# A change to a kernel

A Trainium2 kernel in raw Bass. Each change is traced through the code before it is run; then its result is given, and at the end why.

## The inputs

From the reference program:

~~~python
D_MODEL = 1024
BATCH = 1
SEQ = 1024
DEPTH = 2
GRID_W = 64
CTX_LEN = 256
CHUNK = 128
A_HEADS = 4
A_HEAD_DIM = 128
A_W = A_HEADS * A_HEAD_DIM
B_GROUPS = 4
B_GROUP_DIM = 128
B_W = B_GROUPS * B_GROUP_DIM
AB_IN = 3 * A_W + 2 * B_W
AB_OUT = A_W + B_W
C_HEADS = 16
C_KV_HEADS = 4
C_GROUP = C_HEADS // C_KV_HEADS
C_HEAD_DIM = 64
C_Q_W = C_HEADS * C_HEAD_DIM
C_KV_W = C_KV_HEADS * C_HEAD_DIM
C_IN = 2 * C_Q_W + 2 * C_KV_W
WINDOW = 128
Q_BLOCK = 128
ROPE_BASE = 10000.0
NORM_EPS = 1e-6
NEG_INF = -1e30
N_EVEN = (DEPTH + 1) // 2
N_ODD = DEPTH // 2
DEPTH_2 = 1
D_MIX = D_MODEL
ATTN_WIDTH = D_MIX // 2
HEAD_DIM = 64
N_HEADS = ATTN_WIDTH // HEAD_DIM
CONV_WIDTH = D_MIX - ATTN_WIDTH
CONV_GROUPS = CONV_WIDTH // HEAD_DIM
CONV_K = 31
D_IN = 3 * ATTN_WIDTH + N_HEADS + 2 * CONV_WIDTH
D_FF = int(math.ceil((8 * D_MODEL / 3) / 256) * 256)
N_MOD = 6
EPS = 1e-6
_drawn_inputs = setup_inputs
def setup_inputs(seed=0):
    out = dict(first_inputs(seed))
    for name, value in second_inputs(seed + 1).items():
        if name != "x":
            out[name + "_2"] = value
    return out
def setup_inputs(seed=0):
    import zlib
    import numpy as np
    out = dict(_drawn_inputs(seed))
    spreads = {}
    factors = {'ctx': 4.029,
     'norm_g': 7.674,
     'ada_b': 2.875,
     'v_norm_g': 8.0,
     'spatial_b': 8.0,
     'sink_logit': 8.0,
     'final_g': 2.745,
     'conv_b_2': 40.727,
     'conv_ln_g_2': 16.024,
     'conv_ln_b_2': 64.0,
     'mix_pre_g_2': 3.199,
     'mix_post_g_2': 10.475,
     'ffn_pre_g_2': 3.107,
     'ffn_post_g_2': 12.303,
     'ada_b_2': 3.614}
    for name, (base, spread) in spreads.items():
        noise = np.random.default_rng([zlib.crc32(name.encode()), seed]).standard_normal(out[name].shape)
        drawn = base * np.exp(spread * noise) if base else spread * noise
        out[name] = __import__('jax').numpy.asarray(drawn.astype(out[name].dtype))
    for name, factor in factors.items():
        out[name] = (out[name] * factor).astype(out[name].dtype)
    return out
~~~

## The kernel

This version passes the check below. Parts that the changes do not touch are left out, as marked.

~~~python
import math
from contextlib import ExitStack
import numpy as np
import concourse.bass as bass
from concourse import mybir
F32 = mybir.dt.float32
F32R = mybir.dt.float32r
ALU = mybir.AluOpType
ACT = mybir.ActivationFunctionType
AX = mybir.AxisListType
P = 128
D = 1024
KT = D // P
T = 1024
C = 256
HALF = 512
NB_T = T // P
EPS = 1e-6
NEG = -1e30
# ... lines 20 to 49 left out
def shape_tables():
# ... lines 51 to 55 left out
        both = np.concatenate([np.cos(ang) * s, -np.sin(ang) * s], axis=1)
# ... lines 57 to 60 left out
    both = np.concatenate([np.cos(ang) * s, -np.sin(ang) * s], axis=1)
# ... lines 62 to 71 left out
    left = np.where(m >= q, 0.0, -NEG)
# ... lines 73 to 81 left out
def plan():
# ... lines 83 to 87 left out
        tl.append(dict(kind=kind, name=name, layer=layer, group=group, part=part, ws=ws, kts=kts,
                       mid=mid, last=last, h=h, **kw))
# ... lines 90 to 92 left out
        tl.append(dict(kind=kind, name=name, **kw))
    def ada_beside(*vs):
        return [(v, k, x, slot("raw", ("ada", v, k, x), None)) for v in vs for k in range(KT) for x in range(2)]
    def adav(v, n, first=KT):
# ... lines 97 to 200 left out
    def ada_pool(v, half):
        tiles = [(v, k, x, slot("raw", ("ada", v, k, x), None)) for k in range(4 * half, 4 * half + 4) for x in range(2)]
# ... lines 203 to 319 left out
    def hidden(ch, p, w, last=True, **kw):
        lin(("fi", ch, p), "fi", ch, p, w, last=last, **kw)
    def hidden_out(ch, p, w, last=True, gs=(0, 1)):
# ... lines 323 to 340 left out
    def ada_half(half):
        tiles = [(11, k, x, slot("raw", ("ada", 11, k, x), None)) for k in range(4 * half, 4 * half + 4) for x in range(2)]
# ... lines 343 to 396 left out
def program(nc, a, marks, old):
    TL, SLOTS = plan()
    ctx = ExitStack()
    with ctx:
        slab = ctx.enter_context(nc.sbuf_tensor("slab", [P, 227328 // 4], F32))
        base = [None]
        def at(name, shape, dt, off):
            return nc.alloc_sbuf_tensor_at(name, [P] + shape, dt, offset=BASE + off)
        BASE = 1152
        HREG, WREG, XREG = 0, 81920, 122880
        MREG = 163840
        HXH, HXL = at("HXH", [KT, T], F32R, HREG), at("HXL", [KT, T], F32R, HREG + 32768)
        HCH, HCL = at("HCH", [KT, C], F32R, HREG + 65536), at("HCL", [KT, C], F32R, HREG + 73728)
# ... lines 410 to 435 left out
        IDF, IDR, ONF = small("IDF", [P]), small("IDR", [P], F32R), small("ONF", [P])
        MOD = small("MOD", [12, 2, KT])
        MX, SU, RC = ([small(f"{n}{b}", [4]) for b in range(2)] for n in ("MX", "SU", "RC"))
# ... lines 439 to 445 left out
        EX = o[0]
# ... lines 447 to 469 left out
        KS, VS = at("KS", [4, T + C], F32R, XREG), at("VS", [10, 4, P], F32R, XREG + 20480)
# ... lines 471 to 474 left out
        PB = [at(f"PB{b}", [4, 642], F32, HREG + 16384 + 10272 * b) for b in range(2)]
        PTH, PTL = at("PTH", [5, HALF], F32R, HREG + 36928), at("PTL", [5, HALF], F32R, HREG + 47168)
# ... lines 477 to 482 stand in the diff
        CSUM, CRST = at("CSUM", [T], F32, M), at("CRST", [T], F32, M + 4096)
        CSQ = [at(f"CSQ{b}", [T], F32, M + 8192 + 4096 * b) for b in range(2)]
# ... lines 485 to 510 left out
        PS = ctx.enter_context(nc.psum_tensor("PS", [P, 8, HALF], F32))
# ... lines 512 to 524 left out
        def did(semaphore, *names, by=1):
            counts[semaphore.name] = counts.get(semaphore.name, 0) + by
            for n in names:
                marks[n] = (semaphore, counts[semaphore.name])
        def so_far(semaphore):
            return counts[semaphore.name]
        def upto(*name):
            return of(*name)[1]
        def of(*name):
            name = name[0] if len(name) == 1 else name
            if not old:
                return products_done, 1
            s, v = old[name]
            return semaphores[s.name], v
# ... lines 539 to 542 left out
        products_done, scalar_done = sem("products_done"), sem("scalar_done")
        vector_done, gpsimd_done = sem("vector_done"), sem("gpsimd_done")
# ... lines 545 to 561 left out
        rq_loaded, g_loaded, ot_stored, nb_loaded = (
            [sem(f"{n}{b}") for b in range(2)]
            for n in ("rq_loaded", "g_loaded", "ot_stored", "nb_loaded"))
        HOME = {e["name"]: e["home"] for e in TL if e.get("home")}
# ... lines 566 to 625 left out
        PV_LAG, OTT_AT, OTA_AT = {"c": 3, "f": 2}, {"c": 11, "f": 13}, {"c": 13, "f": 14}
        PT_RING = {"c": 5, "f": 8}
        def spread(which):
            steps = 32 if which == "c" else 16
            tiles = {}
            for z in range(steps):
                n = tcount(z + 1, which) - tcount(z, which)
                for x, u in enumerate(AT[which][n]):
                    tiles.setdefault(4 * z + u, []).append((z, x))
# ... lines 635 to 640 stand in the diff
            return max(TB[which][z, x] for x in range(tile_count(z, which)))
        def weights_of(z, i4):
            return (PB2E, PB2O)[z % 2][z // 2 % 2][i4]
        def step_at(u, at, steps):
            z = (u - at) // 4
            return z if (u - at) % 4 == 0 and 0 <= z < steps else None
# ... lines 647 to 686 left out
        cur, only = 0, None
# ... lines 688 to 728 left out
        def bank(name, b, n=HALF, p0=0, p1=P):
# ... lines 730 to 754 left out
        def x_rows(part, tb, n=1):
# ... lines 756 to 773 left out
        CO_STARTS = (131, 132)
# ... lines 775 to 779 left out
        def store_out(queue, part, tb, x, g=slice(0, 2)):
# ... lines 781 to 786 left out
        def _(sp):
            with nc.allow_non_contiguous_dma(reason="small parameters"):
                sp.dma_start(IDF[:, :], a["t_ident"]).then_inc(rows_loaded, 16)
# ... lines 790 to 824 left out
            def load_q(b):
                kv, hf = b // 2, b % 2
                if b < 2:
                    for j in range(4):
                        sp.wait_ge(q_stored[j], upto("qst", ("q", 1, "h1"), j))
                if b == 1:
                    sp.wait_ge(products_done, upto("job", ("g", 1, "h1")))
                if b >= 2:
                    sp.wait_ge(products_done, upto("sc", "c", 16 * (b - 1) - 1))
                for x in range(2):
                    for half in range(2):
                        src = QXD[x][64 * half:64 * half + 64, 2 * kv:2 * kv + 2, hf * HALF:(hf + 1) * HALF]
                        for o_ in (slice(0, 64), slice(64, P)):
                            sp.dma_start(QS[b % 2][x][o_, half:4:2, :].bitcast(F32), src).then_inc(rq_loaded[b % 2], 16)
                            did(rq_loaded[b % 2], ("rql", b), by=16)
# ... lines 840 to 846 stand in the diff
                    sp.wait_ge(vector_done, upto("XW", 1))
                    sp.wait_ge(products_done, upto("job", ("g", 1, "h1")))
                sp.dma_start(GT[b % 2][:, :, :],
                             GD[:, 2 * kv:2 * kv + 2, hf * HALF:(hf + 1) * HALF]).then_inc(g_loaded[b % 2], 16)
                did(g_loaded[b % 2], ("gl", b), by=16)
            def load_qk(hd):
# ... lines 853 to 861 left out
                for dst, src in ((QH2, QHD), (QL2, QLD), (KS2, None)):
                    for o_, kd in ((slice(0, 64), KHD), (slice(64, P), KLD)):
                        sp.dma_start(dst[b][o_, :].bitcast(F32), (kd if src is None else src)[own_, p_, :]).then_inc(qk_loaded[b], 16)
                        did(qk_loaded[b], ("qkl", hd), by=16)
            def load_nb(hd):
                if hd >= 2:
                    sp.wait_ge(vector_done, upto("mx", "f", 4 * (2 * (hd - 2) + 1) + 3))
# ... lines 869 to 898 left out
            def load_rows(n):
                if n == 1:
                    sp.wait_ge(products_done, upto("sc", "c", 111))
                else:
                    sp.wait_ge(vector_done, upto("mx", "f", 55))
                for pair in range(4 if n == 1 else 2):
                    if n == 1:
                        sp.wait_ge(ot_stored[0], upto("ost", "c", 2 * pair))
                    elif pair == 0:
                        sp.wait_ge(ot_stored[0], upto("ost", "f", 0))
                        sp.wait_ge(ot_stored[1], upto("ost", "f", 1))
                    else:
                        sp.wait_ge(ot_stored[0], upto("ost", "f", 2))
                        sp.wait_ge(ot_stored[1], upto("ost", "f", 3, 0))
# ... lines 913 to 934 stand in the diff
                if f == 8:
                    store_v()
# ... lines 937 to 944 left out
                    load_rows(2)
# ... lines 946 to 1010 left out
        def _(pool):
            g = nc.gpsimd
            def split(n):
                r, m = RPOS[n], HALF
                pool.wait_ge(raw_loaded[r], upto("raw", n))
                if SLOTS[n][1][:2] == ("b2", "f"):
# ... lines 1017 to 1019 left out
                    g.tensor_tensor(WFL[:, :], RAW[:, r, 0:8 * KT], WFH[:, :].bitcast(F32), ALU.subtract).then_inc(gpsimd_done, 1)
# ... lines 1021 to 1042 left out
                g.tensor_tensor(WL[:, sw, 0:m], raw_of(n)[:, 0:m], WH[:, sw, 0:m].bitcast(F32), ALU.subtract).then_inc(gpsimd_done, 1)
# ... lines 1044 to 1060 left out
            def ada_tile(v, k, x, n):
                acc, cond = ada_acc(v, None, x)[:, :], CS[:, k, 2:3] if v >= 6 else CS[:, k, 0:1]
                pool.wait_ge(raw_loaded[RPOS[n]], upto("raw", n))
                if k == 0:
                    g.tensor_scalar(acc, raw_of(n), cond, 0.0, ALU.mult, ALU.add).then_inc(gpsimd_done, 1)
                else:
                    pool.wait_ge(gpsimd_done, so_far(gpsimd_done))
                    tmp = ATMP[1 if v < 8 else 0 if v < 11 else 2][:, :]
                    g.tensor_scalar(tmp, raw_of(n), cond, 0.0, ALU.mult, ALU.add).then_inc(gpsimd_done, 1)
                    did(gpsimd_done, ("ada_product", v, k, x))
                    pool.wait_ge(gpsimd_done, upto("ada_product", v, k, x))
                    g.tensor_tensor(acc, tmp, acc, ALU.add).then_inc(gpsimd_done, 1)
                did(gpsimd_done, ("ada_acc", v, None, k, x), ("rawfree", n))
            def page_weights(e):
# ... lines 1075 to 1083 left out
                def low(pg, i):
# ... lines 1085 to 1088 left out
                    g.tensor_tensor(WL[:, unit_slot(u), :], src, WH[:, unit_slot(u), :].bitcast(F32), ALU.subtract).then_inc(gpsimd_done, 1)
# ... lines 1090 to 1115 left out
            for e in TL:
# ... lines 1117 to 1146 left out
                ahead = [x["ws"][-1] for x in TL[:TL.index(e)] if x.get("ws")]
# ... lines 1148 to 1153 left out
                left = list(e["ada"])
                if left:
                    done[0] = left[-1][-1] + 1
                if e["kind"] == "attc":
                    pool.wait_ge(products_done, upto("job", ("adac", 5, 1)))
                    pool.wait_ge(vector_done, upto("kr", ("q", 1, "h1"), 3))
                    pool.wait_ge(products_done, upto("job", ("g", 1, "h1")))
# ... lines 1161 to 1176 stand in the diff
                            n = (4 * (s % 2) + i4 + 1) * P
                            pool.wait_ge(vector_done, upto("rc", "f", 4 * s + i4))
                            x = weights_of(s, i4)[:, :]
                            g.tensor_scalar(x, x, RC[s % 2][:, i4:i4 + 1], 1.0, ALU.mult, ALU.mult).then_inc(gpsimd_done, 1)
                            did(gpsimd_done, ("P", "f", s, i4))
                            if left and i4 in (0, 3):
                                ada_tile(*left.pop(0))
            split_until(len(SLOTS))
        @block.tensor
        def _(pe):
            mm = nc.tensor.matmul
            def three(out, wh, wl, xh, xl, first, last, group=True):
                kw = {} if group else {"skip_group_check": True}
                mm(out, wh, xh, start=first, stop=False, **kw)
                mm(out, wh, xl, start=False, stop=False, **kw)
                return mm(out, wl, xh, start=False, stop=last, **kw)
            def stat(name, n, part):
# ... lines 1194 to 1198 left out
                mm(bank(name, 0, w), ONF[:, :], sum_of(n, part)[:, 0:w], start=True, stop=True).then_inc(products_done, 1)
                did(products_done, ("job", name))
                if n == 2:
# ... lines 1202 to 1204 left out
                    mm(bank(name, 1, w), EPSM[:, :], SUM2[part][:, 0:w], start=False, stop=True).then_inc(products_done, 1)
# ... lines 1206 to 1315 left out
            for e in TL:
# ... lines 1317 to 1477 left out
                elif kind == "dft":
                    for x, r in enumerate((e["odd"], e["odd"] + 2)):
                        for q in range(2):
                            for i in range(2):
# ... lines 1482 to 1485 left out
                                for cs in range(2):
                                    w_ = slice(cs * 256, cs * 256 + 256)
# ... lines 1488 to 1495 left out
                elif kind == "dftc":
                    pe.wait_ge(vector_done, upto("AB", 9))
                    hc = [x[:, :, :].rearrange("p k c -> p (k c)") for x in (HCH, HCL)]
                    for kt in range(2):
                        n = e["ws"][kt]
                        pe.wait_ge(gpsimd_done, upto("w", n))
                        for cs in range(2):
                            w_ = slice(cs * 256, cs * 256 + 256)
# ... lines 1504 to 1518 left out
                elif kind == "yrows":
                    ch, half = e["ch"], e["half"]
                    off = PARTS[part][0] + half * 256
                    for k in range(KT):
                        pe.wait_ge(vector_done, upto("yadd", ch - 1, k // 4, part))
                        for t2 in range(2):
                            mm(bank(name, 2 * t2 + k // 4)[:, (k % 4) * P:(k % 4 + 1) * P],
                               Y[:, k, off + t2 * P:off + (t2 + 1) * P], IDF[:, :], is_transpose=True, start=k % 4 == 0, stop=False, skip_group_check=True)
                    for t2 in range(2):
# ... lines 1528 to 1536 left out
                        did(products_done, ("rows", part, 2 * half + t2), ("job", name),
                            *[("used", n) for w_ in e["wout"] for n in w_ if half + t2 == 2])
                elif kind == "attc":
# ... lines 1540 to 1545 stand in the diff
                            pe.wait_ge(*of("free", prev[name][1]))
                        if s < 32:
                            kv, i = s // 8, s % 8
# ... lines 1549 to 1554 stand in the diff
                            p0 = 1 if i in (0, 7) else 0
                            b0 = i - 1 if i > 0 else 0
                            nblk = 3 - p0
                            A_ = PS[:, sb, (1 + p0) * P:HALF]
                            kx = KS[:, kv, b0 * P:(b0 + nblk) * P]
                            mm(A_, qh, kx, start=True, stop=False, skip_group_check=True)
                            mm(A_, ql, kx, start=False, stop=True, skip_group_check=True)
                            B_ = PS[:, sb + 1, 0:256]
                            mm(B_, qh, KS[:, kv, T:T + C], start=True, stop=False)
                            ins = mm(B_, ql, KS[:, kv, T:T + C], start=False, stop=True)
                            hd = kv * 4 + h
                            if i == 0 or (h < 2 and i in (1, 7)):
                                sink = (PS[:, sb, p0 * P + 127:p0 * P + 128] if h < 2 else PS[:, sb + 1, 256:257])
# ... lines 1568 to 1591 stand in the diff
                            did(products_done, ("tr", "c", tb))
# ... lines 1593 to 1600 stand in the diff
                    for u in range(max(tiles) + PV_LAG["f"] + 1):
                        s, i4 = u // 4, u % 4
                        if u == 6:
                            conv_sums(("cvar", "x"), 2)
                        if u == min(tiles) + PV_LAG["f"]:
                            pe.wait_ge(*of("free", prev[name][1]))
                        if s < 16:
# ... lines 1608 to 1613 left out
                            else:
                                pe.wait_ge(vector_done, upto("mx", "f", u - 2))
                            pe.wait_ge(qk_loaded[hd % 2], upto("qkl", hd))
                            q = slice(i * P, (i + 1) * P)
                            for b in range(G + 1):
                                w_ = min(n - b * HALF, HALF)
# ... lines 1620 to 1628 left out
                        for z, j in tiles.get(u - PV_LAG["f"], []):
                            tb, hd, G = TB["f"][z, j], z // 2, z % 2
                            c0 = max(0, j - 4 * G) * P
                            last = j == 4 * G + 3
# ... lines 1633 to 1636 left out
                            pe.wait_ge(vector_done, upto("ptl", "f", tb))
                            mm(PS[:, 6 + z % 2, c0:HALF], VS2[hd % 2][:, j, :], PT2H[:, tb % PT_RING["f"], c0:HALF],
                               start=j == 0, stop=False, skip_group_check=True)
                            mm(PS[:, 6 + z % 2, c0:HALF], VS2[hd % 2][:, j, :], PT2L[:, tb % PT_RING["f"], c0:HALF],
                               start=False, stop=last, skip_group_check=True).then_inc(products_done, 1)
                            did(products_done, ("pvt", "f", tb), *([("pv", "f", z)] if last else []))
                        for z, j in tiles.get(u, []):
                            tb = TB["f"][z, j]
                            if tb >= 2:
                                pe.wait_ge(vector_done, upto("ptl", "f", tb - 2))
# ... lines 1647 to 1652 left out
                        if u in WO_STARTS:
                            if u == 71:
                                pe.wait_ge(vector_done, upto("mx", "f", 63))
                            lin_step(next(x for x in TL if x["name"] == ("wo", 0, "h0")), *WO_STARTS[u])
        @block.scalar
        def _(act):
            A = nc.scalar.activation
            stg, outn = [0], []
            def high_q(name, j):
                act.wait_ge(vector_done, upto("kr", name, j))
                at_ = QLINS.index(name)
# ... lines 1664 to 1672 left out
                act.dma_start(QXD[x][:, group * 4 + j, off:off + w], SQ[x][j][:, :].bitcast(F32)).then_inc(q_stored[j], 16)
                did(q_stored[j], ("qst", name, j), by=16)
# ... lines 1675 to 1680 stand in the diff
                did(scalar_done, ("pth", "c", tb))
            def weights_high2(z, j):
                tb, c0 = TB["f"][z, j], max(0, j - 4 * (z % 2)) * P
                act.wait_ge(products_done, upto("tr", "f", tb))
                if tb >= PT_RING["f"]:
                    act.wait_ge(products_done, upto("pvt", "f", tb - PT_RING["f"]))
                A(PT2H[:, tb % PT_RING["f"], c0:HALF], PS[:, 4 + tb % 2, c0:HALF], ACT.Copy).then_inc(scalar_done, 1)
                did(scalar_done, ("pth", "f", tb))
            def pv_act(z):
                act.wait_ge(products_done, upto("pv", "c", z))
                if z:
                    act.wait_ge(vector_done, upto("ota", z - 1))
# ... lines 1693 to 1712 left out
            def conv_square(j):
                act.wait_ge(vector_done, upto("cc", j))
                if j >= 2:
                    act.wait_ge(vector_done, upto("csqr", 1))
# ... lines 1717 to 1723 stand in the diff
                did(ot_stored[b % 2], ("ost", "c", b), by=16)
            def store_low(name):
# ... lines 1726 to 1732 left out
            def split_home(group, off, j, lo):
                if group == "v2":
                    return VSD[off + j * P:off + (j + 1) * P, :, lo, :]
                return {"q2": (QHD, QLD), "k2": (KHD, KLD)}[group][lo][:, j, off:off + HALF]
# ... lines 1737 to 1749 left out
            for e in TL:
# ... lines 1751 to 1754 left out
                if kind == "params":
# ... lines 1756 to 1773 left out
                    A(IDR[:, :], IDF[:, :], ACT.Copy).then_inc(scalar_done, 1)
# ... lines 1775 to 1798 left out
                elif kind == "sum":
                    n = e["n"]
                    w = PARTS[part][1]
                    for i, k in enumerate(e.get("ks", range(KT))):
# ... lines 1803 to 1813 left out
                        first = name in HOME and k == 0
                        A(sum_of(n, part)[:, 0:w] if first else tm(name, i, w), src, ACT.Square).then_inc(scalar_done, 1)
# ... lines 1816 to 2146 left out
                elif kind in ("abfetch", "abload"):
# ... lines 2148 to 2165 left out
                    hh = HXH[:, n, :] if n < 8 else HCH[:, 4 * (n - 8):4 * (n - 7), :].rearrange("p k c -> p (k c)")
# ... lines 2167 to 2286 left out
                elif kind == "attc":
                    tiles = spread("c")
                    for u in range(4 * 31 + OTT_AT["c"] + 1):
# ... lines 2290 to 2297 left out
                        if s < 32:
                            i = s % 8
                            lo = (128 if i in (0, 7) else 0) + h // 2
                            x = PB[s % 2][:, h, lo:641 + h // 2]
                            act.wait_ge(vector_done, upto("mx", "c", u))
                            A(x, x, ACT.Exp, scale=-1.0, bias=MX[s % 2][:, h:h + 1],
                              accum_out=SU[s % 2][:, h:h + 1]).then_inc(scalar_done, 1)
# ... lines 2305 to 2310 left out
                elif kind == "attf":
                    tiles = spread("f")
                    for u in range(4 * 15 + OTT_AT["f"] + 1):
# ... lines 2314 to 2323 left out
                        if s < 16:
                            n = (4 * (s % 2) + i4 + 1) * P
                            x = weights_of(s, i4)[:, :]
                            act.wait_ge(vector_done, upto("mx", "f", u))
                            A(x, x, ACT.Exp, scale=-1.0, bias=MX[s % 2][:, i4:i4 + 1],
                              accum_out=SU[s % 2][:, i4:i4 + 1]).then_inc(scalar_done, 1)
# ... lines 2330 to 2355 left out
        def _(dve):
            v = nc.vector
            def rope(name, j, off, w, dst=None):
# ... lines 2359 to 2371 left out
                v.tensor_tensor(x if dst is None else dst, x, y, ALU.add).then_inc(vector_done, 1)
                did(vector_done, ("kr", name, j), ("tm", (name, 2 * j + 1)), *([("tm", (name, 2 * j))] if dst is not None else []))
            def low_q(name, j):
                dve.wait_ge(scalar_done, upto("sq", name, j, 0))
                v.tensor_tensor(SQ[1][j][:, :], RX[j][:, :], SQ[0][j][:, :].bitcast(F32), ALU.subtract).then_inc(vector_done, 1)
                did(vector_done, ("sq", name, j, 1))
            def pv_dve(z):
# ... lines 2379 to 2383 left out
                o_ = OT[b % 2][:, :, i * P:(i + 1) * P]
                v.tensor_tensor(o_[0:64], src[0:64, 0, :, :], OTT[0:64, :, :], ALU.add).then_inc(vector_done, 1)
# ... lines 2386 to 2393 stand in the diff
                    dve.wait_ge(g_loaded[b % 2], upto("gl", b))
                    v.tensor_tensor(OT[b % 2][:, :, :], OT[b % 2][:, :, :], GT[b % 2][:, :, :], ALU.mult).then_inc(vector_done, 1)
                    did(vector_done, ("og", b))
# ... lines 2397 to 2411 left out
            def low_rows(n, part, ks):
                b = 0 if part == "h0" else 1
                for k in ks:
                    if part == "h0" and n == 1:
                        dve.wait_ge(gpsimd_done, upto("ada_acc", 10, None, KT - 1, 1))
                        if k == 1:
                            dve.wait_ge(products_done, upto("pvt", "c", TB["c"][31, 1]))
                        if k > 1:
                            dve.wait_ge(products_done, upto("pv", "c", 31))
                    if part == "h0" and n == 2:
                        if k >= 4:
                            dve.wait_ge(products_done, upto("tr", "f", TB["f"][15, {7: 4, 6: 6, 5: 7, 4: 7}[k]]))
# ... lines 2424 to 2426 left out
                    v.tensor_tensor(hs(part, k, 1), rows_of(n, part, k), hs(part, k, 0).bitcast(F32), ALU.subtract).then_inc(vector_done, 1)
# ... lines 2428 to 2430 left out
            for e in TL:
# ... lines 2432 to 2450 left out
                elif kind == "small":
                    dve.wait_ge(scalar_done, upto("swh"))
                    dve.wait_ge(scalar_done, upto("smallh"))
                    v.tensor_tensor(SWL[:, :, :].rearrange("p h q -> p (h q)"), bank(name, 0),
                                        SWH[:, :, :].rearrange("p h q -> p (h q)").bitcast(F32), ALU.subtract).then_inc(vector_done, 1)
                    did(vector_done, ("free", name))
                    v.tensor_tensor(CHL[:, :], CHRAW[:, :], CHH[:, :].bitcast(F32), ALU.subtract).then_inc(vector_done, 1)
                    did(vector_done, "small_split")
                elif kind == "adav":
                    vv, n = e["v"], e["n"]
                    for k in e["ks"]:
                        for x in range(2):
                            w_ = e["ws"][k]
                            dve.wait_ge(raw_loaded[RPOS[w_]], upto("raw", w_))
# ... lines 2465 to 2533 left out
                elif kind in ("stat", "statpost"):
# ... lines 2535 to 2538 left out
                    v.reciprocal(rstd_of(n, part, w), r_[:, 0:w]).then_inc(vector_done, 1)
                    did(vector_done, ("rstd", n, part))
                    dve.wait_ge(vector_done, so_far(vector_done))
                elif kind == "apply":
# ... lines 2543 to 2552 left out
                    def lo(i):
                        k = ks[i]
                        dve.wait_ge(scalar_done, upto("hi", n, part, k))
                        v.scalar_tensor_tensor(hs(part, k, 1), tm(name, i, w), shift(n, part, k), hs(part, k, 0).bitcast(F32),
                                               ALU.add, ALU.subtract).then_inc(vector_done, 1)
# ... lines 2558 to 2568 left out
                elif kind == "xw":
                    dve.wait_ge(scalar_done, upto("sq1", 2, part))
                    v.reciprocal(R1[part][:, :], R1[part][:, :]).then_inc(vector_done, 1)
# ... lines 2572 to 2579 left out
                elif kind in ("lin", "tok", "kv"):
# ... lines 2581 to 2584 left out
                    elif layer == "ab" and group == "xb" and part == "h1":
# ... lines 2586 to 2591 left out
                        v.tensor_tensor(x0, x0, x1, ALU.subtract).then_inc(vector_done, 1)
# ... lines 2593 to 2761 left out
                elif kind == "abload":
                    n = e["a"]
                    hl = HXL[:, n, :] if n < 8 else HCL[:, 4 * (n - 8):4 * (n - 7), :].rearrange("p k c -> p (k c)")
                    hh = HXH[:, n, :] if n < 8 else HCH[:, 4 * (n - 8):4 * (n - 7), :].rearrange("p k c -> p (k c)")
# ... lines 2766 to 2833 left out
                elif kind == "pages":
# ... lines 2835 to 2845 left out
                    def hidden_low(pg, p):
# ... lines 2847 to 2850 left out
                        v.tensor_tensor(AHL[:, x, c0:c0 + HALF], tm(name, t), AHH[:, x, c0:c0 + HALF].bitcast(F32),
                                        ALU.subtract).then_inc(vector_done, 1)
# ... lines 2853 to 2900 left out
                elif kind == "yrows":
                    for t2 in range(2):
# ... lines 2903 to 2915 left out
                        v.reciprocal(r, r).then_inc(vector_done, 1)
# ... lines 2917 to 2986 left out
                elif kind == "flog":
                    FA, FB, FC = (x[0:8, :] for x in FL)
                    dve.wait_ge(scalar_done, upto("fln"))
                    v.tensor_tensor(FC, FC, FB, ALU.subtract).then_inc(vector_done, 1)
# ... lines 2991 to 2996 left out
                elif kind == "cmean":
                    dve.wait_ge(scalar_done, upto("cmu"))
                    for j in range(4):
                        v.tensor_tensor(CA[:, j, :], CA[:, j, :], CRST[:, :], ALU.subtract).then_inc(vector_done, 1)
# ... lines 3001 to 3012 left out
                elif kind == "attc":
                    dve.wait_ge(masks_loaded, upto("masksm"))
                    tiles = spread("c")
# ... lines 3016 to 3025 stand in the diff
                            low(z, ti)
                        z = step_at(u, OTA_AT["c"], 32)
                        if z is not None:
                            pv_dve(z)
                        if s < 32:
                            i = s % 8
                            lo, x = (128 if i in (0, 7) else 0), h // 2
                            mask = {0: MK0, 7: MK7}.get(i, MKM)
                            src = PS[:, 2 * (u % 2):2 * (u % 2) + 2, :].rearrange("p b n -> p (b n)")[:, 127 + lo + x:768 + x]
                            dve.wait_ge(products_done, upto("sc", "c", u))
                            if s >= 2:
                                dve.wait_ge(products_done, upto("tr", "c", last_tile(s - 2, "c")))
                            v.tensor_tensor_reduce(out=PB[s % 2][:, h, lo + x:641 + x], in0=src, in1=mask[:, x:641 - lo + x],
# ... lines 3039 to 3051 stand in the diff
                            low_rows(1, "h0", CO_LOW[u])
                elif kind == "attf":
                    tiles = spread("f")
                    def low2(z, j):
                        tb, c0 = TB["f"][z, j], max(0, j - 4 * (z % 2)) * P
                        w_ = tb % PT_RING["f"]
# ... lines 3058 to 3061 left out
                        dve.wait_ge(scalar_done, upto("pth", "f", tb))
                        v.tensor_tensor(PT2L[:, w_, c0:HALF], PS[:, 4 + tb % 2, c0:HALF],
                                        PT2H[:, w_, c0:HALF].bitcast(F32), ALU.subtract).then_inc(vector_done, 1)
                        did(vector_done, ("ptl", "f", tb))
                    for u in range(4 * 15 + OTA_AT["f"] + 1):
# ... lines 3067 to 3081 left out
                        if 1 <= u <= 64:
                            y, b, hh = u - 1, (u - 1) // 4 % 2, (u - 1) % 4
                            dve.wait_ge(scalar_done, upto("exp", "f", y))
                            if y >= 8:
                                dve.wait_ge(gpsimd_done, upto("P", "f", y // 4 - 2, hh))
                            v.reciprocal(RC[b][:, hh:hh + 1], SU[b][:, hh:hh + 1]).then_inc(vector_done, 1)
# ... lines 3088 to 3097 left out
                        if u in CONV_TAIL[0:4]:
                            x = CRST[:, CONV_TAIL.index(u) * 256:(CONV_TAIL.index(u) + 1) * 256]
                            v.reciprocal(x, x).then_inc(vector_done, 1)
# ... lines 3101 to 3128 left out
~~~

## The check

Each version is built for the chip and then run in the instruction-level simulator with its race detector on. The run must end, and the outputs must be finite and agree with the reference within bounds. A version can fail by a data race, a semaphore race, a deadlock, NaN or inf, wrong values, a read of memory that it has not written, or a refusal by the build. The simulator fills memory that was never written with NaN and refuses most reads of bytes that still belong to an earlier tile.

## Change 1, to the kernel above

~~~diff
--- before.py
+++ after.py
@@ -477,6 +477,8 @@
         OT = [at(f"OT{b}", [2, HALF], F32, M + 8192 + 4096 * b) for b in range(2)]
         GT = [at(f"GT{b}", [2, HALF], F32, M + 16384 + 4096 * b) for b in range(2)]
         OTT = at("OTT", [2, P], F32, M + 24576)
+        PTF = [at(f"PTF{b}", [HALF], F32, EX + 4096 + 2048 * b) for b in range(4)]
+        RCB = [at(f"RCB{b}", [4, 64], F32, EX + 12288 + 1024 * b) for b in range(2)]
         MKM, MK0, MK7 = at("MKM", [642], F32, M + 25600), at("MK0", [514], F32, M + 28192), at("MK7", [514], F32, M + 30272)
         SINK = at("SINK", [16], F32, M + 32352)
         U = at("U", [4, T + TAPS - 1], F32, M)
@@ -635,6 +637,23 @@
             return tiles
         TILES = {w: [x for u, xs in sorted(spread(w).items()) for x in xs] for w in "cf"}
         TB = {w: {x: n for n, x in enumerate(TILES[w])} for w in "cf"}
+        POOL_C = (0,)
+        C_LAG = {x: 4 if x[1] in POOL_C else PV_LAG["c"] for x in TILES["c"]}
+        SPREAD_C, PRODUCTS_C = spread("c"), {}
+        for u0, xs_ in sorted(SPREAD_C.items()):
+            for x in xs_:
+                PRODUCTS_C.setdefault(u0 + C_LAG[x], []).append(x)
+        FIRST_C, LAST_C = {}, {}
+        for u0 in sorted(PRODUCTS_C):
+            for x in PRODUCTS_C[u0]:
+                FIRST_C.setdefault(x[0], x)
+                LAST_C[x[0]] = x
+        ADA_AT = [u0 for u0 in range(4, 124) if u0 % 4 == 0 or (u0 % 4 == 3 and u0 // 4 % 5 < 3)][:48]
+        GATE_AT = 15
+        SCALES = {}
+        for z in range(32):
+            for r in range(2):
+                SCALES[{30: 128, 31: 130}.get(z, 4 * z + 10) + r] = (z, r)
         def tile_count(z, which):
             return tcount(z + 1, which) - tcount(z, which)
         def last_tile(z, which):
@@ -840,7 +859,7 @@
             def load_g(b):
                 kv, hf = b // 2, b % 2
                 if b >= 2:
-                    sp.wait_ge(vector_done, upto("og", b - 2))
+                    sp.wait_ge(*of("og", b - 2))
                 else:
                     for j in range(3):
                         sp.wait_ge(*of("tm", (("g", 1, "h1"), 1 + j)))
@@ -913,22 +932,27 @@
                     sp.dma_start(LR[0][:, 2 * pair:2 * pair + 2, :],
                                  OD[:, 2 * pair:2 * pair + 2, 0:HALF]).then_inc(rows_back[pair], 16)
                     did(rows_back[pair], ("lr", n, "h0", pair), by=16)
+            ATT_LOADS = {}
+            for b in range(2, 8):
+                c = next((x for x in range(4, 48) if ADA_AT[x - 4] >= 16 * b - 14), 48)
+                ATT_LOADS.setdefault(c, []).append(b)
             def beside(n):
                 c, f = n - first_ada(8), n - first_wo
                 if n == RSLOTS:
                     load_small()
                 if c == -8:
                     load_q(0)
-                if 0 <= c <= 48 and c % 8 == 0:
-                    if c // 8 < 6:
-                        load_g(c // 8)
-                    else:
-                        load_q(7)
-                        load_g(6)
-                        load_g(7)
-                        load_rows(1)
-                if 0 <= c < 48 and c % 8 == 4:
-                    load_q(c // 8 + 1)
+                if c == 0:
+                    load_g(0)
+                    load_g(1)
+                if c == 4:
+                    load_q(1)
+                for b in range(2, 8):
+                    if c in ATT_LOADS and b in ATT_LOADS[c]:
+                        load_g(b)
+                        load_q(b)
+                if c == 48:
+                    load_rows(1)
                 if f == 0:
                     load_qk(0)
                     load_nb(0)
@@ -1161,16 +1185,42 @@
                 else:
                     pool.wait_ge(cum_stored, upto("cumst"))
                 if e["kind"] == "attc":
-                    for s in range(32):
-                        i = s % 8
-                        lo = 129 if i in (0, 7) else 1
-                        for h in range(4):
-                            pool.wait_ge(vector_done, upto("rc", "c", 4 * s + h))
-                            x = PB[s % 2][:, h, lo:641]
-                            g.tensor_scalar(x, x, RC[s % 2][:, h:h + 1], 1.0, ALU.mult, ALU.mult).then_inc(gpsimd_done, 1)
-                            did(gpsimd_done, ("P", "c", s, h))
-                            if left and s + h and h in (3, 0):
-                                ada_tile(*left.pop(0))
+                    def split_tile(z, ti):
+                        tb = TB["c"][z, ti]
+                        w_ = tb % PT_RING["c"]
+                        pool.wait_ge(scalar_done, upto("ptf", z, ti))
+                        if tb >= PT_RING["c"]:
+                            pool.wait_ge(products_done, upto("pvt", "c", tb - PT_RING["c"]))
+                        g.tensor_scalar(PTH[:, w_, :], PTF[z % 4][:, :], 1.0, 0.0, ALU.mult, ALU.add).then_inc(gpsimd_done, 1)
+                        did(gpsimd_done, ("pth", "c", tb))
+                        pool.wait_ge(gpsimd_done, upto("pth", "c", tb))
+                        g.tensor_tensor(PTL[:, w_, :], PTF[z % 4][:, :], PTH[:, w_, :].bitcast(F32), ALU.subtract).then_inc(gpsimd_done, 1)
+                        did(gpsimd_done, ("ptl", "c", tb), ("ptf_free", z))
+                    def spread_reciprocals(z):
+                        pool.wait_ge(vector_done, upto("rc", "c", z))
+                        if z >= 2:
+                            pool.wait_ge(products_done, upto("rb", z - 2, 1))
+                        g.tensor_scalar(RCB[z % 2][:, :, :], RC[z % 2][:, :].unsqueeze(2).broadcast_to([P, 4, 64]), 1.0, 1.0,
+                                        ALU.mult, ALU.mult).then_inc(gpsimd_done, 1)
+                        did(gpsimd_done, ("rcb", z))
+                    for u in range(4 * 31 + 9):
+                        z = step_at(u, 5, 32)
+                        if z is not None:
+                            spread_reciprocals(z)
+                        for z, ti in SPREAD_C.get(u - 1, []):
+                            if ti in POOL_C:
+                                split_tile(z, ti)
+                        z = step_at(u, GATE_AT, 32)
+                        if z is not None and z % 4 == 3:
+                            b = z // 4
+                            pool.wait_ge(vector_done, upto("ota", z))
+                            pool.wait_ge(vector_done, upto("gr", z, 1))
+                            g.tensor_tensor(OT[b % 2][:, :, :], OT[b % 2][:, :, :], GT[b % 2][:, :, :], ALU.mult).then_inc(gpsimd_done, 1)
+                            did(gpsimd_done, ("og", b))
+                        if u in ADA_AT:
+                            if u >= 8:
+                                pool.wait_ge(vector_done, upto("mx", "c", u - 4))
+                            ada_tile(*left[ADA_AT.index(u)])
                 else:
                     for s in range(16):
                         for i4 in range(4):
@@ -1540,6 +1590,16 @@
                     pe.wait_ge(*of("free", prev[name][0]))
                     pe.wait_ge(vector_done, upto("nsk"))
                     tiles = spread("c")
+                    def turn_reciprocals(z, r):
+                        if (z, r) == (31, 0):
+                            pe.wait_ge(vector_done, upto("gr", 30, 0))
+                        if (z, r) == (31, 1):
+                            pe.wait_ge(vector_done, upto("gr", 30, 1))
+                        pe.wait_ge(gpsimd_done, upto("rcb", z))
+                        nc.tensor.transpose(PS[:, 2 * r + 1, 384:HALF],
+                                            RCB[z % 2][:, 2 * r:2 * r + 2, :].rearrange("p h d -> p (h d)"),
+                                            IDF[:, :]).then_inc(products_done, 1)
+                        did(products_done, ("rb", z, r))
                     for u in range(max(tiles) + PV_LAG["c"] + 1):
                         s, h = u // 4, u % 4
                         if u == min(tiles):
@@ -1549,6 +1609,10 @@
                             sb = 2 * (u % 2)
                             if u >= 2:
                                 pe.wait_ge(vector_done, upto("mx", "c", u - 2))
+                            if u in SCALES:
+                                turn_reciprocals(*SCALES[u])
+                            if u - 2 in SCALES:
+                                pe.wait_ge(vector_done, upto("gr", *SCALES[u - 2]))
                             pe.wait_ge(rq_loaded[(s // 4) % 2], upto("rql", s // 4))
                             q = slice((i % 4) * P, (i % 4 + 1) * P)
                             qh, ql = (QS[(s // 4) % 2][x][:, h, q] for x in range(2))
@@ -1568,24 +1632,27 @@
                                 ins = mm(sink, ONF[0:1, :], NSK[0:1, hd:hd + 1], start=True, stop=True)
                             ins.then_inc(products_done, 1)
                             did(products_done, ("sc", "c", u))
-                        for z, ti in tiles.get(u - PV_LAG["c"], []):
+                        if 128 <= u < 132:
+                            pe.wait_ge(vector_done, upto("mx", "c", 126 + u % 2))
+                            turn_reciprocals(*SCALES[u])
+                        for z, ti in PRODUCTS_C.get(u, []):
                             tb, p_ = TB["c"][z, ti], key_blocks(z)[ti]
                             kv, i = z // 8, z % 8
                             blk = 8 + p_ - 3 if p_ >= 3 else (p_ - 1 if i == 0 else 5 + p_ if i == 7 else i - 1 + p_)
-                            last = ti == tile_count(z, "c") - 1
-                            if ti == 0 and z >= 2:
+                            first, last = FIRST_C[z] == (z, ti), LAST_C[z] == (z, ti)
+                            if first and z >= 2:
                                 pe.wait_ge(vector_done, upto("pvfree", "c", z - 2))
-                            pe.wait_ge(vector_done, upto("ptl", "c", tb))
-                            mm(PS[:, 6 + z % 2, :], VS[:, blk, kv, :], PTH[:, tb % PT_RING["c"], :], start=ti == 0, stop=False)
+                            pe.wait_ge(*of("ptl", "c", tb))
+                            mm(PS[:, 6 + z % 2, :], VS[:, blk, kv, :], PTH[:, tb % PT_RING["c"], :], start=first, stop=False)
                             mm(PS[:, 6 + z % 2, :], VS[:, blk, kv, :], PTL[:, tb % PT_RING["c"], :], start=False,
                                stop=last).then_inc(products_done, 1)
                             did(products_done, ("pvt", "c", tb), *([("pv", "c", z)] if last else []))
                         for z, ti in tiles.get(u, []):
                             tb, p_ = TB["c"][z, ti], key_blocks(z)[ti]
                             if tb >= 2:
-                                pe.wait_ge(vector_done, upto("ptl", "c", tb - 2))
+                                pe.wait_ge(*of("turned", "c", tb - 2))
                             for hh in range(4):
-                                pe.wait_ge(gpsimd_done, upto("P", "c", z, hh))
+                                pe.wait_ge(scalar_done, upto("exp", "c", 4 * z + hh))
                                 ins = nc.tensor.transpose(PS[:, 4 + tb % 2, hh * P:(hh + 1) * P],
                                                           PB[z % 2][:, hh, 1 + p_ * P:1 + (p_ + 1) * P], IDF[:, :])
                             ins.then_inc(products_done, 1)
@@ -1593,8 +1660,10 @@
                         if u in CO_STARTS:
                             if u == CO_STARTS[0]:
                                 pe.wait_ge(vector_done, upto("mx", "c", 127))
+                            else:
+                                pe.wait_ge(vector_done, upto("gr", 31, 1))
                             lin_step(next(x for x in TL if x["name"] == ("co", 0, "h0")), 0,
-                                     (0, 1) if u == CO_STARTS[0] else (2, 3))
+                                     (0, 2) if u == CO_STARTS[0] else (1, 3))
                 elif kind == "attf":
                     pe.wait_ge(scalar_done, upto("masks2"))
                     tiles = spread("f")
@@ -1675,6 +1744,12 @@
             def weights_high(z, ti):
                 tb = TB["c"][z, ti]
                 act.wait_ge(products_done, upto("tr", "c", tb))
+                if ti in POOL_C:
+                    if z >= 4:
+                        act.wait_ge(gpsimd_done, upto("ptf_free", z - 4))
+                    A(PTF[z % 4][:, :], PS[:, 4 + tb % 2, :], ACT.Copy).then_inc(scalar_done, 1)
+                    did(scalar_done, ("ptf", z, ti), ("turned", "c", tb))
+                    return
                 if tb >= PT_RING["c"]:
                     act.wait_ge(products_done, upto("pvt", "c", tb - PT_RING["c"]))
                 A(PTH[:, tb % PT_RING["c"], :], PS[:, 4 + tb % 2, :], ACT.Copy).then_inc(scalar_done, 1)
@@ -1717,7 +1792,7 @@
                 A(CSQ[j % 2][:, :], CA[:, j, :], ACT.Square).then_inc(scalar_done, 1)
                 did(scalar_done, ("csq", j))
             def store_o(act, b):
-                act.wait_ge(vector_done, upto("og", b))
+                act.wait_ge(*of("og", b))
                 kv, hf = b // 2, b % 2
                 act.dma_start(OD[:, 2 * kv:2 * kv + 2, hf * HALF:(hf + 1) * HALF],
                               OT[b % 2][:, :, :]).then_inc(ot_stored[b % 2], 16)
@@ -2386,8 +2461,6 @@
                 did(vector_done, ("ota", z))
                 v.tensor_tensor(o_[64:P], src[64:P, 1, :, :], OTT[64:P, :, :], ALU.add).then_inc(vector_done, 1)
                 did(vector_done, ("ota", z), ("pvfree", "c", z), ("free", "attc"))
-                if i == 3 and b < 7:
-                    gated(b)
             def gated(b):
                 if True:
                     dve.wait_ge(vector_done, so_far(vector_done))
@@ -3016,10 +3089,12 @@
                     def low(z, ti):
                         tb = TB["c"][z, ti]
                         w_ = tb % PT_RING["c"]
+                        if ti in POOL_C:
+                            return
                         dve.wait_ge(scalar_done, upto("pth", "c", tb))
                         v.tensor_tensor(PTL[:, w_, :], PS[:, 4 + tb % 2, :], PTH[:, w_, :].bitcast(F32),
                                         ALU.subtract).then_inc(vector_done, 1)
-                        did(vector_done, ("ptl", "c", tb))
+                        did(vector_done, ("ptl", "c", tb), ("turned", "c", tb))
                     for u in range(4 * 31 + OTA_AT["c"] + 1):
                         s, h = u // 4, u % 4
                         for z, ti in tiles.get(u - 1, [])[:1]:
@@ -3039,13 +3114,21 @@
                                                    scale=1.0, scalar=3e38, op0=ALU.add, op1=ALU.min,
                                                    accum_out=MX[s % 2][:, h:h + 1]).then_inc(vector_done, 1)
                             did(vector_done, ("mx", "c", u))
-                        if 1 <= u <= 128:
-                            y, b, hh = u - 1, (u - 1) // 4 % 2, (u - 1) % 4
-                            dve.wait_ge(scalar_done, upto("exp", "c", y))
-                            if y >= 8:
-                                dve.wait_ge(gpsimd_done, upto("P", "c", y // 4 - 2, hh))
-                            v.reciprocal(RC[b][:, hh:hh + 1], SU[b][:, hh:hh + 1]).then_inc(vector_done, 1)
-                            did(vector_done, ("rc", "c", y))
+                        z = step_at(u, 5, 32)
+                        if z is not None:
+                            dve.wait_ge(scalar_done, upto("exp", "c", 4 * z + 3))
+                            if z >= 2:
+                                dve.wait_ge(gpsimd_done, upto("rcb", z - 2))
+                            v.reciprocal(RC[z % 2][:, :], SU[z % 2][:, :]).then_inc(vector_done, 1)
+                            did(vector_done, ("rc", "c", z))
+                        if u in SCALES:
+                            z, r = SCALES[u]
+                            b = z // 4
+                            dve.wait_ge(products_done, upto("rb", z, r))
+                            dve.wait_ge(g_loaded[b % 2], upto("gl", b))
+                            x = GT[b % 2][:, r, z % 4 * P:(z % 4 + 1) * P]
+                            v.tensor_tensor(x, PS[:, 2 * r + 1, 384:HALF], x, ALU.mult).then_inc(vector_done, 1)
+                            did(vector_done, ("gr", z, r))
                         for z, ti in tiles.get(u - 1, [])[1:]:
                             low(z, ti)
                         if u in CO_LOW:
~~~

### Trace

1. Hunks in order.
- New buffers: PTF[0..3] at EX+4096..12287 and RCB[0..1] at EX+12288..14335.
- Tables: POOL_C, C_LAG, PRODUCTS_C, FIRST_C/LAST_C, ADA_AT, SCALES.
- load_g waits `of("og", b-2)`. The SP order of load_g/load_q follows ATT_LOADS.
- Pool loses the P scaling. It gains split_tile, spread_reciprocals, the gate product and a new ada placement.
- PE adds transposes of RCB into bank 2r+1, columns 384:512, reorders the value products, waits on "turned" and exp, and changes the co bank pairs.
- ACT copies ti 0 tiles to PTF. store_o waits `of("og", b)`.
- DVE drops the gate for b<7, skips ti 0, takes one reciprocal per z and multiplies GT by the turned reciprocals.

2. ADA_AT: multiples of 4 from 4 to 120 give 30. Values 4q+3 with q%5<3 and q in 1..30 give 18. The total is 48, matching 3 × 16 tiles, and the last is u=123, inside `range(4 * 31 + 9)`. Nothing is left unaccumulated.

3. Arithmetic. Softmax weights are now unnormalised, so every output column needs 1/sum. RCB[:, 2r:2r+2, :] transposed puts head 2r+half on partitions 64·half.., with queries on columns. QS slot `half:4:2` holds head 2j+half, and GT[:, r, query] has the same layout. Each z multiplies its own 128 columns once for each r, so the scale is applied exactly once.

4. Operands. Pool touches PTF, PTH, PTL, RCB, RC, OT and GT, all in SBUF. The DVE product has one PSUM input and one SBUF input. The PE transpose has a 128×128 fp32 SBUF input. All are legal. EX=o[0] has its surroundings left out, so what else lives at EX+4096 cannot be read here.

5. PTF ring: ACT waits `ptf_free` z-4 and only one ti 0 tile exists per z, so z%4 is safe. PTH/PTL slots: Pool waits pvt tb-5, and ACT does so for the others. DVE writes PTL after pth, which carries that wait. PE waits `of("ptl")`, and on Pool that mark follows pth on its own semaphore. PE overwrites bank 4+tb%2 only after "turned": ACT's copy for Pool tiles, DVE's subtraction otherwise. These close.

6. Product order. Lag 4 for ti 0 may swap it behind ti 1 if both share a step. start=first and stop=last come from FIRST_C/LAST_C, so only the true first clears bits. The ti 0 product falls no later than the loop's end unless its step is max(tiles), which ti 3 follows.

7. RC/SU/RCB. rc(z) runs at DVE step 4z+5, before mx(4z+8), which exp(4z+8) waits on; so SU is read before it is rewritten. RC reuse waits rcb z-2. RCB reuse waits rb(z-2,1), which PE issues at 4z+3, before Pool's need at 4z+5. For z=31, rb(29,1) is at 127. Good. PB reuse still waits the last transpose of s-2.

8. PSUM for z=0: (0,0) at u=10 writes bank 1 columns 384:512 after mx 8. B_ of u=10 writes 0:256 and its start clears only bits. DVE reads after rb. PE at u=12 waits gr(0,0) before its scores. A middle trip, (15,0), at u=70: next bank 1 use is u=72, wait present.

9. Tail: does (30,0) at u=128 wait for gr(29,0), read from the same bytes by DVE at step 126? The printed wait is `upto("mx", "c", 126 + u % 2)`, and gr(29,0) is issued after mx 126. So that wait alone does not cover it. Step 127's transposes wait "turned" of tb-2. z=30 has five tiles, so with one to three steps before its last, some step carries at least two. If a double is at 126 or 127, tb-2 is a DVE tile whose low runs at DVE step 127, after gr(29,0). A double elsewhere would leave a gap. AT is in left-out lines.

10. Likewise (30,1) at 129 needs gr(29,1), after mx 127. If step 128 transposes a tile tb, that waits tb-2. With a double at 126, that is the second tile of 126, whose low comes in the `[1:]` loop of step 127, after gr. With a double at 127 it is a tile of 127, lowered at 128. Both would cover. z=31 has four tiles, and there the code adds explicit gr(30,0) and gr(30,1) waits. That pattern fits a schedule in which the z=30 pair is covered.

11. Co start: u=131 uses banks 0 and 2 after mx 127, while gr(31,*) reads banks 1 and 3. u=132 waits gr(31,1) before banks 1 and 3. Closed.

12. SP order, load_g(b) against og(b-2) at Pool step 16b-5.
- b=2: c=10, and Pool needs tiles 0..8 before step 27.
- b=3: c=17, needs 0..14 before 43.
- b=5: window 66..74 holds 67, 68, 71, 72, four tiles, and x is index+4.
- b=6: 83, 84, 87, 88, again four.
- b=7: 100, 103, 104.

Each is loaded before SP blocks. load_q(b) then waits sc 16(b-1)-1, already past. No cycle.

13. Gate: Pool at 4z+15 waits ota(z) (step 4z+13) and gr(z,1) (4z+11). b=7 would be step 139, outside Pool's loop; gated(7) stays on DVE, with its call left out. store_o's place in ACT's loop is left out too. If it stood well before step 4z+15 with ptf copies behind it, ACT and Pool could block each other, but no printed line shows that.

14. Weighing. The riskiest new access is the PE transpose into bank 1 or 3 at u=128/129 against DVE's gr(29,*). It is closed only through `pe.wait_ge(*of("turned", "c", tb - 2))`, if the five-tile spread doubles in a middle step. The Pool, ring and SP counts all fit. The forecast leans to a pass, with a race in the tail as the main alternative and a hang at store_o next.

Verdict before the run: it passes the check (chance of passing: 62 in 100).

### Result

The version failed with a data race.

~~~text
PsumBankConflict: PSUM bank conflict (core 0): PE WRITE(PS) and the earlier DVE READ(PS) both use PSUM bank 3, partitions 0-31, and nothing orders them: the earlier instruction is DVE instruction #1108 and engine PE is only synchronized with DVE instructions through #1107.
Prior Instruction I-26566 : DVE TensorTensor wait:S[g_loaded1]>=64 out=[dt.float32@GT1_179_set+640:[[1024, 128], [1, 128]]] in=[dt.float32@PS_set+1920:[[4096, 128], [1, 128]], dt.float32@GT1_179_set+640:[[1024, 128], [1, 128]]] op=AluOpType.mult  update:S[vector_done]++1
Current Instruction I-12618 :  PE Matmult wait:S[gpsimd_done]>=609 out=[dt.float32@PS_set+1920:[[4096, 128], [1, 128]]] in=[dt.float32@IDF_94_set:[[128, 128], [1, 128]], dt.float32@RCB0_185_set+128:[[256, 128], [1, 128]]] start_tensor_calc=True stop_tensor_calc=True is_transpose=True tile_size=(128, 128) tile_position=(0, 0)  update:S[products_done]++1
~~~

## Trying a fix

PE writes bank 3 (1920 = 3*512 + 384) from RCB0+128: an even z with r=1. The earlier DVE product touches GT1+640, so z%4=1, r=1; `g_loaded1 >= 64` is the fourth load, b=7, so z=29. The pair is `gr` (29,1) at DVE step 127 and the transpose of (30,1) at u=129. There PE waits `mx` 127, which DVE issues immediately before (29,1): #1107, then #1108. The added tail line `126 + u % 2` set this off. Step 10 relied on tile waits, which did not cover it; the tile schedule is left out. A repair must supply `gr` (29,1) before that transpose. `turn_reciprocals` already does this for z=31; extending it to z=30 also makes the same reuse of bank 1, (30,0) after (29,0), explicit.

~~~diff
--- before.py
+++ after.py
@@ -1592,8 +1592,6 @@
                     tiles = spread("c")
                     def turn_reciprocals(z, r):
-                        if (z, r) == (31, 0):
-                            pe.wait_ge(vector_done, upto("gr", 30, 0))
-                        if (z, r) == (31, 1):
-                            pe.wait_ge(vector_done, upto("gr", 30, 1))
+                        if z >= 30:
+                            pe.wait_ge(vector_done, upto("gr", z - 1, r))
                         pe.wait_ge(gpsimd_done, upto("rcb", z))
                         nc.tensor.transpose(PS[:, 2 * r + 1, 384:HALF],
~~~

Both tail pairs now wait for the DVE read of the same bank two steps earlier, so #1108 is ordered before the write. The new waits close no cycle: `gr` (29,0) and (29,1) need transposes that PE issued at 126 and 127, scores up to 127 and the gate rows of b=7, loaded well before. The z=31 waits are unchanged. What remains is a fault the stop hid in the last steps, the `co` start, the final gate or the values. Chance of passing: 80 in 100.

The patched version passed the check.

The run confirms that the patched `turn_reciprocals` orders (30,1) after the read of (29,1). It does not test the two orders apart: the same hunk also orders (30,0) after (29,0), a pair the failing run had passed without a report. The patch cures the fault on the simulator, with no chip run. It gives up only PE's freedom to run past `gr` (29,r) in steps 128 and 129; the change stays whole.

## Why change 1 failed

The Trainium skill's PSUM page says that a TensorE write and a VectorE read in one bank and quadrant at once raise an error and spoil the data. Here they also touch the same bytes, so on a chip the product could come out wrong. Before the change DVE's last read of a score bank was its `mx`, so that wait was enough. The change's `if u - 2 in SCALES:` covers the new read, but only under `if s < 32:`.

The trace in hindsight. Step 10 went wrong. Step 9 had found that the mx wait stops one DVE instruction short, and step 10 carried this to `gr(29,1)` "after mx 127". It then closed the gap through `pe.wait_ge(*of("turned", "c", tb - 2))` by trying a double tile only at 126 or 127.

With one tile each at 126, 127 and 128, for instance after a double at 125, tb-2 at step 128 is the tile of 126. Its `low` runs first in DVE step 127, before mx 127, and covers nothing. Step 9's claim that a double elsewhere than at 126 or 127 leaves a gap for `gr(29,0)` is also too broad: with a double at 125 and one tile each at 126 and 127, tb-2 at step 127 is the second tile of 125, whose `low` runs in the `[1:]` loop of DVE step 126, after `gr(29,0)`. Such a schedule would fit a run that passed (30,0) and stopped at (30,1); `AT` is left out, so it is only likely.

Step 10 also took the explicit z=31 waits as a sign that z=30 was covered, which is intent and not an ordering. Step 14 then ranked a pass above a gap that no printed line closed. The recounted numbers of steps 2, 7 and 12 hold.

To carry over. When PSUM columns are reused in a software pipeline, follow the reader's wait into the tail steps where the branch holding it no longer runs, and check that the awaited mark is that of the last reader, or of something ordered after it, rather than one issued just before it.
